# A change to a kernel

A Trainium2 kernel in Tile for eight cores. Each change is traced through the code before it is run; then its result is given, and at the end why.

## The inputs

From the reference program:

~~~python
D_MODEL = 2048
BATCH = 1
SEQ = 256
DEPTH = 2
CTX_LEN = 256
GRID_W = 64
D_MIX = D_MODEL
MLA_HEADS = 8
MLA_NOPE = 128
MLA_ROPE = 64
MLA_V = 128
MLA_W = MLA_HEADS * MLA_V
Q_LORA = 512
KV_LORA = 256
ROPE_THETA = 10000.0
Q_BLOCK = 128
SCALE = (MLA_NOPE + MLA_ROPE) ** -0.5
HY_W = D_MIX - MLA_W
CONV_W = 3
FILT_EMB = 33
FILT_HIDDEN = 64
FILT_TARGET = 1e-2
FILT_FAST_DECAY = 0.3
FILT_SLOW_DECAY = 1.5
EPS = 1e-6
OFF_Q = 0
OFF_KV = OFF_Q + Q_LORA
OFF_KR = OFF_KV + KV_LORA
OFF_GM = OFF_KR + MLA_ROPE
OFF_HY = OFF_GM + MLA_W
OFF_GH = OFF_HY + 3 * HY_W
N_IN = OFF_GH + HY_W
kernel_name = "hymba_mla_hyena_prefix_dit"
F32 = jnp.float32
_drawn_inputs = setup_float32
def setup_float32(seed: int = 0) -> dict:
    key = jax.random.key(0)
    ks = iter(jax.random.split(key, 32))
    def nrm(shape, s):
        return jax.random.normal(next(ks), shape, F32) * s
    def gain(shape):
        return 1.0 + nrm(shape, 0.05)
    return {
        "x": nrm((BATCH, SEQ, D_MODEL), 1.0),
        "c": nrm((BATCH, D_MODEL), 1.0),
        "ctx": nrm((BATCH, CTX_LEN, D_MODEL), 1.0),
        "c_ctx": nrm((D_MODEL,), 1.0),
        "ada_w": nrm((DEPTH, D_MODEL, 3 * D_MODEL), 0.5 * D_MODEL ** -0.5),
        "ada_b": nrm((DEPTH, 3 * D_MODEL), 0.01),
        "pre_g": gain((DEPTH, D_MODEL)),
        "w_in": nrm((DEPTH, D_MODEL, N_IN), D_MODEL ** -0.5),
        "q_norm_g": gain((DEPTH, Q_LORA)),
        "w_uq": nrm((DEPTH, Q_LORA, MLA_HEADS * (MLA_NOPE + MLA_ROPE)), Q_LORA ** -0.5),
        "kv_norm_g": gain((DEPTH, KV_LORA)),
        "w_ukv": nrm((DEPTH, KV_LORA, MLA_HEADS * (MLA_NOPE + MLA_V)), KV_LORA ** -0.5),
        "conv_w": nrm((DEPTH, CONV_W, 3 * HY_W), CONV_W ** -0.5),
        "conv_b": nrm((DEPTH, 3 * HY_W), 0.02),
        "filt_w1": nrm((DEPTH, FILT_EMB, FILT_HIDDEN), FILT_EMB ** -0.5),
        "filt_b1": nrm((DEPTH, FILT_HIDDEN), 0.1),
        "filt_freq": gain((DEPTH, FILT_HIDDEN)),
        "filt_w2": nrm((DEPTH, FILT_HIDDEN, FILT_HIDDEN), FILT_HIDDEN ** -0.5),
        "filt_b2": nrm((DEPTH, FILT_HIDDEN), 0.1),
        "filt_w3": nrm((DEPTH, FILT_HIDDEN, 2 * HY_W), FILT_HIDDEN ** -0.5),
        "hy_D": nrm((DEPTH, HY_W), 1.0),
        "grp_g_mla": gain((DEPTH, MLA_W)),
        "grp_g_hy": gain((DEPTH, HY_W)),
        "w_out": nrm((DEPTH, D_MIX, D_MODEL), D_MIX ** -0.5),
        "post_g": gain((DEPTH, D_MODEL)),
    }
def setup_float32(seed=0):
    import zlib
    import numpy as np
    out = dict(_drawn_inputs(seed))
    spreads = {}
    factors = {'ada_b': 2.745,
     'q_norm_g': 8.0,
     'kv_norm_g': 3.339,
     'conv_b': 5.001,
     'filt_freq': 3.584,
     'grp_g_mla': 3.481,
     'grp_g_hy': 4.139}
    for name, (base, spread) in spreads.items():
        noise = np.random.default_rng([zlib.crc32(name.encode()), seed]).standard_normal(out[name].shape)
        drawn = base * np.exp(spread * noise) if base else spread * noise
        out[name] = __import__('jax').numpy.asarray(drawn.astype(out[name].dtype))
    for name, factor in factors.items():
        out[name] = (out[name] * factor).astype(out[name].dtype)
    return out
def setup_inputs():
    return {k: jnp.asarray(v).astype(jnp.bfloat16) for k, v in setup_float32(0).items()}
~~~

## The kernel

This version passes the check below. Parts that the changes do not touch are left out, as marked.

~~~python
import math
import numpy as np
import ml_dtypes
from concourse import mybir
import concourse.bass as bass
BF = mybir.dt.bfloat16
F32 = mybir.dt.float32
ACTF = mybir.ActivationFunctionType
ALU = mybir.AluOpType
AX = mybir.AxisListType
ALL8 = ("core_a", "core_b", "hbm")
GROUPS = [list(range(8))]
# ... lines 13 to 21 left out
def _constants():
# ... lines 23 to 29 left out
    for r in range(8):
        for l in range(2):
            row = 28 + l * 4 + r if r < 4 else (36 + l * 2 + r - 4 if r < 6 else 43)
# ... lines 33 to 37 left out
    C, S = np.cos(ang), np.sin(ang)
# ... lines 39 to 43 left out
    row = np.repeat(np.arange(rows), 64)
# ... lines 45 to 54 left out
    L = 256
# ... lines 56 to 59 left out
    zT = z.T
# ... lines 61 to 67 left out
def kernel(tc, ins, outs):
# ... lines 69 to 73 left out
    z_d = nc.inline_tensor(z_np, name="const_z")
# ... lines 75 to 77 left out
    with ExitStack() as es:
        pool = es.enter_context(tc.sbuf_pool(name="one", bufs=1))
        wk = es.enter_context(tc.sbuf_pool(name="work", bufs=2))
        psp = es.enter_context(tc.psum_pool(name="ps", bufs=8))
        def ps(shape, dt=F32, name="ps"):
            return psp.tile(shape, dt, name=name, tag="ps")
        def T(shape, dt, name):
            return pool.tile(shape, dt, name=name)
        from contextlib import contextmanager
        class Exchange:
            def __init__(self, cc, dsts):
                self.cc, self.dsts, self.inc = cc, dsts, {}
            def send(self, i, src, **kw):
                self.inc[i] = self.cc.remote_dma_broadcast_einops(self.dsts[i], src, remote_sem=self.cc.sems[i], **kw)
            def wait(self, i):
                self.cc.wait_inc(self.cc.sems[i], self.inc[i], acquire=[self.dsts[i]])
        @contextmanager
        def exchange(dsts):
            with tc.collective(replica_groups=GROUPS, shared_outs=dsts, sems=len(dsts)) as cc:
                yield Exchange(cc, dsts)
        def coll(dst, src, **kw):
            with exchange([dst]) as ex:
                ex.send(0, src, **kw)
                ex.wait(0)
# ... lines 102 to 104 left out
        def bulk(out_ap, in_ap):
            d = sp.dma_start(out=out_ap, in_=in_ap)
            if len(chain) >= 4:
                tc.add_manual_dep(d.ins, chain[-4].ins.name, DEP, reason="throttle")
            if held:
                tc.add_manual_dep(d.ins, held.pop().ins.name, DEP, reason="behind an exchange")
            chain.append(d)
        def hold(ins):
            held[:] = [ins]
# ... lines 114 to 118 left out
        def load_ada(l, m, k):
            t = adat[l, m, k] = wk.tile([128, 8, 256], BF, name=f"ada{l}{m}{k}", tag="ada", bufs=8)
            v = ins["ada_w"][l].rearrange("(h k p) (m g) -> h m p k g", p=128, h=2, m=3)
            bulk(t[:], v[k, m][:, :, feat])
# ... lines 123 to 125 left out
        idn = idt[:]
        prm = T([64, 128], BF, "prm")
        nc.gpsimd.memset(prm[:], 1.0)
        zT = T([33, 256], F32, "zT")
        fw1 = T([33, 2, 64], BF, "fw1")
        fw2 = T([128, 64], BF, "fw2")
        crow = T([10, 256], BF, "crow")
        frow = T([3, 128], BF, "frow")
        xr = T([128, 4, 256], BF, "xr")
        for s, nm in enumerate(("x", "ctx")):
            nc.scalar.dma_start(out=xr[:, 2 * s:2 * s + 2, :], in_=ins[nm][0].rearrange("(t p) f -> p t f", p=128))
            cv = ins["c"][0] if s == 0 else ins["c_ctx"][:]
            nc.scalar.dma_start(out=cst[16 * s:16 * s + 16, :], in_=cv.rearrange("(k p) -> k p", p=128))
        load_ada(0, 1, 0)
        load_ada(0, 1, 1)
        sp.dma_start(out=crow[0:6, :], in_=ins["ada_b"].rearrange("l (m g) -> (l m) g", m=3)[:, feat])
        sp.dma_start(out=crow[6:8, :], in_=ins["pre_g"][:, feat])
        sp.dma_start(out=crow[8:10, :], in_=ins["post_g"][:, feat])
        xs = T([128, 4], F32, "xs")
        junk2 = T([128, 256], BF, "junk2")
        for t in range(2):
            nc.vector.scalar_tensor_tensor(junk2[:], xr[:, t, :], 1.0, xr[:, t, :], ALU.mult, ALU.mult, accum_out=xs[:, t:t + 1])
        junk3 = T([128, 256], BF, "junk3")
        for t in range(2, 4):
            last = nc.scalar.activation(junk3[:], xr[:, t, :], ACTF.Square, accum_out=xs[:, t:t + 1])
        hold(last)
        load_ada(0, 0, 0)
        load_ada(0, 0, 1)
        GCOL = {"lora": 0, "x0": 1856, "x1": 2880, "v": 3904, "gh": 4928, "gm": 832}
        win = {}
        def load_win(l, g, c):
            if c == 0:
                win[l, g] = pool.tile([128, 2, 8, 128], BF, name=f"win{l}{g}", tag=f"win{g}")
            v = ins["w_in"][l].rearrange("(h i c p) n -> c h p i n", p=128, h=2, c=2)
            bulk_cols = bass.ds(pid * 128 + GCOL[g], 128)
            for h in range(2):
                bulk(win[l, g][:, c, h * 4:(h + 1) * 4, :], v[c, h][:, :, bulk_cols])
        load_win(0, "lora", 0)
        load_win(0, "lora", 1)
# ... lines 165 to 169 left out
        def load_small(l):
            a = T([128, 4, 192], BF, f"wuq{l}")
            bulk(a[:], ins["w_uq"][l].rearrange("(k p) n -> p k n", p=128))
            b = T([128, 2, 256], BF, f"wukv{l}")
            bulk(b[:], ins["w_ukv"][l].rearrange("(k p) n -> p k n", p=128))
            wuq[l], wukv[l] = a, b
# ... lines 176 to 182 stand in the diff
        onest = T([128, 128], BF, "onest")
        nc.vector.memset(onest[:], 1.0)
        ones = onest[:]
        cd = T([128, 2688], BF, "cd")
        Fw = cd[:, 0:1024].rearrange("p (a b) -> p a b", a=2)
# ... lines 188 to 192 left out
        def rsq(dst, src, scale):
            m = wk.tile(list(dst.shape), F32, name="rsm", tag=f"rsm{dst.shape[1]}", bufs=3)
            nc.vector.tensor_scalar(m[:], src, scale, EPS, ALU.mult, ALU.add)
# ... lines 196 to 198 left out
        def rsq_act(dst, src, scale):
            m = wk.tile(list(dst.shape), F32, name="rsa", tag=f"rsa{dst.shape[1]}", bufs=3)
            nc.scalar.activation(m[:], src, ACTF.Sqrt, bias=epst[:], scale=scale)
            nc.vector.reciprocal(dst, m[:])
        def load_sqrt():
            m = wk.tile([128, 1], F32, name="rsl", tag="rsl")
            nc.scalar.activation(m[:], epst[:], ACTF.Sqrt)
        def act_copy(dst, src, **kw):
            nc.scalar.activation(dst, src, ACTF.Copy, **kw)
        FP = 520
        A, SH, G, hxg = {}, {}, {}, {}
        sT = T([128, 16, 2], BF, "sT")
        cpar = T([128, 2, 10], F32, "cpar")
        EVERY = dict(repeat="R p f -> S p R f")
        def warm(n):
            pt = ps([128, 512], name="pwarm")
            for _ in range(n):
                nc.tensor.matmul(pt[:], idn, xr[:, 0:2, :].rearrange("p a b -> p (a b)"), start=True, stop=True)
        def silu_c():
            cT = ps([128, 32], BF, "cT")
            nc.tensor.transpose(cT[:], cst[:], idn[0:32, 0:32])
            cth = T([128, 32], F32, "cth")
            nc.scalar.activation(cth[:], cT[:], ACTF.Tanh, scale=0.5)
            csil = T([128, 32], F32, "csil")
            nc.vector.scalar_tensor_tensor(csil[:], cth[:], 1.0, cT[:], ALU.add, ALU.mult)
            nc.vector.tensor_scalar(sT[:].rearrange("p k v -> p v k"), csil[:].rearrange("p (v k) -> p v k", v=2), 0.5, None, ALU.mult)
# ... lines 225 to 238 left out
        def ada_scale(l):
            t = A[l] = T([128, 2, 2], F32, f"A{l}")
            for b, pt in enumerate(ada_acc(l, 1)):
                nc.vector.tensor_scalar(t[:, b], pt[:], cpar[:, b, l * 3 + 1:l * 3 + 2], cpar[:, b, 6 + l:7 + l], ALU.add, ALU.mult)
# ... lines 243 to 250 left out
        def token_rows(r, nm):
            nt = r.shape[1]
            rb = wk.tile([128, nt], BF, name="rb" + nm, tag="rb", bufs=4)
            nc.vector.tensor_copy(rb[:], r)
            pt = ps([128, nt * 128], name="row" + nm)
            for t in range(nt):
                nc.tensor.matmul(pt[:, t * 128:(t + 1) * 128], rb[:, t:t + 1].to_broadcast([128, 128]), idn, start=True, stop=True)
            return pt
        def modulate(l, b, src):
            hl = wk.tile([128, 512], BF, name="hxl", tag="hxl")
            nc.vector.tensor_scalar(hl[:, 0:256], src[:, 0:256], A[l][:, b, 0:1], SH[l][:, b, 0:1], ALU.mult, ALU.add)
            modulate.last = nc.scalar.activation(hl[:, 256:512], src[:, 256:512], ACTF.Identity, bias=SH[l][:, b, 1:2], scale=A[l][:, b, 1:2])
            return hl[:]
# ... lines 264 to 303 left out
        def filt3():
            for l in range(2):
                for t in range(2):
# ... lines 307 to 311 left out
                    nc.vector.tensor_tensor(hs[:, t, l, :], hh[:, 0], hh[:, 1], ALU.add)
                    if t == 0:
                        nc.vector.tensor_tensor(hs[0:1, 0, l, :], hs[0:1, 0, l, :], hyd[:, l, :], ALU.add)
                    nc.vector.tensor_tensor(hd[:, t, l, :], hh[:, 0], hh[:, 1], ALU.subtract)
        def filt4():
            for f in range(4):
                pt = ps([128, 256])
                src = hs if f < 2 else hd
                for t in range(2):
                    nc.tensor.matmul(pt[:], Fw[:, t, f * 128:(f + 1) * 128], src[:, t].rearrange("p l c -> p (l c)"), start=(t == 0), stop=(t == 1))
                act_copy(kf[:, f].rearrange("p l c -> p (l c)"), pt[:], scale=1.0 / 256)
        prmT = T([128, 64], F32, "prmT")
        gg = T([128, 64], F32, "gg")
        lgain = T([128, 2], F32, "lgain")
        def params():
            pt = ps([128, 64], BF)
            nc.tensor.transpose(pt[:], prm[:], idn[0:64, 0:64])
            nc.vector.tensor_copy(prmT[:], pt[:])
            plg = ps([128, 2])
            nc.tensor.matmul(plg[:], prm[:], oh[:], start=True, stop=True)
            nc.vector.tensor_copy(lgain[:], plg[:])
            nc.vector.tensor_scalar(gg[:], prmT[:], 0.5, None, ALU.mult)
        class Layer:
# ... lines 335 to 339 left out
            def proj(self, g, c):
                n = 512 if g == "lora" else self.n
                if c == 0:
                    self.acc[g] = ps([128, n], name="p" + g)
                pt, w = self.acc[g], win[self.l, g]
                for kk in range(8):
                    nc.tensor.matmul(pt[:], w[:, c, kk, :], hxg[self.l, c][:, kk, 0:n],
                                     start=(c == 0 and kk == 0), stop=(c == 1 and kk == 7))
            def tok_sums(self, sq, nt):
                pt = ps([128, nt])
# ... lines 350 to 362 stand in the diff
            def conv(self, g):
                l, pt, m = self.l, self.acc[g], {"x0": 0, "x1": 1, "v": 2}[g]
                col = lambda j: prmT[:, l * 9 + j * 3 + m: l * 9 + j * 3 + m + 1]
                b = prmT[:, 18 + l * 3 + m: 19 + l * 3 + m]
                o = wk.tile([128, self.nseg, 256], BF, name=f"cv{g}", tag=f"cv{g}", bufs=1)
                pv = pt[:].rearrange("p (s t) -> p s t", t=256)
                nc.scalar.activation(o[:].rearrange("p s t -> p (s t)"), pt[:], ACTF.Identity, bias=b, scale=col(1))
                nc.vector.scalar_tensor_tensor(o[:, :, 1:256], pv[:, :, 0:255], col(0), o[:, :, 1:256], ALU.mult, ALU.add)
                nc.vector.scalar_tensor_tensor(o[:, :, 0:255], pv[:, :, 1:256], col(2), o[:, :, 0:255], ALU.mult, ALU.add)
                setattr(self, "c" + g, o)
            def mul_u(self):
                self.u = wk.tile([128, self.n], BF, name="u", tag="u", bufs=1)
                flat = lambda t: t[:].rearrange("p s t -> p (s t)")
                nc.vector.tensor_tensor(self.u[:], flat(self.cx1), flat(self.cv), ALU.mult)
            def u_transpose(self):
                put = ps([128, 2, self.nseg, 128], BF)
                for s in range(self.nseg):
                    for t in range(2):
                        nc.tensor.transpose(put[:, t, s, :], self.u[:, s * 256 + t * 128: s * 256 + (t + 1) * 128], idn)
                self.uT = wk.tile([128, 2, self.nseg, 128], BF, name="uT", tag="uT", bufs=1)
                nc.vector.tensor_copy(self.uT[:], put[:])
            def u_freq(self):
                self.U = wk.tile([128, 4, self.nseg, 128], BF, name="U", tag="U", bufs=1)
                for half in range(2):
                    pU = ps([128, 2, self.nseg, 128])
# ... lines 388 to 392 left out
                    act_copy(self.U[:, half * 2: half * 2 + 2], pU[:])
            def freq_mul(self):
# ... lines 395 to 405 left out
                nc.vector.tensor_tensor(Y[:, 2:4], Y[:, 2:4], tm2[:], ALU.add)
                self.Y = Y
            def y_time(self):
                self.py = ps([128, self.n], name="py")
                for s in range(self.nseg):
                    for f in range(4):
                        nc.tensor.matmul(self.py[:, s * 256:(s + 1) * 256], self.Y[:, f, s, :], Iv[:, f, :], start=(f == 0), stop=(f == 3))
            def gate(self, g):
                pt = self.acc[g]
                th = wk.tile([128, self.n], BF, name="th", tag="th")
                nc.scalar.activation(th[:], pt[:], ACTF.Tanh, scale=0.5)
                sg = wk.tile([128, self.n], BF, name="s" + g, tag="s" + g, bufs=1)
                nc.vector.scalar_tensor_tensor(sg[:], th[:], 1.0, pt[:], ALU.add, ALU.mult)
                setattr(self, "s" + g, sg)
# ... lines 420 to 425 stand in the diff
                self.sent = nc.vector.tensor_copy(y[:, n:n + 2 * nt].bitcast(F32), pt[:])
                return y[:, 0:n + 2 * nt].bitcast(F32)
            def branch_tiles(self, nm):
                y = wk.tile([128, FP], BF, name="y" + nm, tag="y" + nm, bufs=1)
                sq = wk.tile([128, self.n], BF, name="q" + nm, tag="sq")
                return y, sq
            def branch_dst(self, nm):
                t = pool.tile([128, 8, FP], BF, name="yg" + nm, tag={"h": "ygh", "m": "lg"}[nm])
                setattr(self, "g" + nm, t)
                return t[:, :, 0:self.n + self.n // 64].bitcast(F32)
            def branch_rstd(self, nm):
                n, nt = self.n, self.n // 128
                st = getattr(self, "g" + nm)[:, :, n:n + 2 * nt].bitcast(F32).rearrange("p r t -> p t r")
                m = wk.tile([128, nt], F32, name=f"sm{nm}", tag=f"sm{nm}", bufs=1)
                nc.vector.tensor_reduce(m[:], st, AX.X, ALU.add)
# ... lines 441 to 453 stand in the diff
                cs = slice(s * 256, (s + 1) * 256)
# ... lines 455 to 465 stand in the diff
                pz = ps([128, 256], name="pz" + nm)
                for r in range(8):
                    nc.tensor.matmul(pz[:], g[:, r, t * 128:(t + 1) * 128], w[:, r, :], start=(r == 0), stop=(r == 7))
                return pz
            def q_proj(self):
                l, n, lg = self.l, self.n, self.lg
                pqn = ps([128, n], name="pqn")
                for k in range(4):
                    nc.tensor.matmul(pqn[:], wuq[l][:, k, 0:128], lg[:, k, 0:n], start=(k == 0), stop=(k == 3))
                pqr = ps([64, n], name="pqr")
# ... lines 476 to 479 left out
                act_copy(self.qr[:], pqr[:])
                act_copy(self.qn[:], pqn[:])
            def stat_rstd(self, src, nt, width, nm):
                m = wk.tile([128, nt], F32, name=f"sm{nm}", tag=f"sm{nm}", bufs=1)
                nc.vector.tensor_reduce(m[:], src, AX.X, ALU.add)
                r = wk.tile([128, nt], F32, name=f"sr{nm}", tag=f"sr{nm}", bufs=1)
                rsq(r[:], m[:], 1.0 / width)
                return r
            def lora_stats(self):
                st = self.lg[:, :, 512:520].bitcast(F32).rearrange("p r t -> p t r")
                self.rkv = self.stat_rstd(st[:, :, 4:6], 4, 256, "kv")
                self.rq = self.stat_rstd(st[:, :, 0:4], 4, 512, "q")
            def kv_rows(self):
                prk = token_rows(self.rkv[:], "k")
                nc.vector.tensor_scalar(self.rq[:], self.rq[:], SCALE, None, ALU.mult)
                self.rkr = wk.tile([128, 512], BF, name="rkr", tag="row", bufs=2)
                act_copy(self.rkr[:], prk[:])
            def rope(self, dst, src):
                pr = ps([64, 256])
# ... lines 499 to 502 left out
                nc.vector.tensor_tensor(dst, dst, rs[:], ALU.add)
            def rope_k(self):
                lg = self.lg
                self.kr = wk.tile([64, 512], BF, name="kr", tag="kr", bufs=1)
                act_copy(self.kr[:, 256:512], lg[0:64, 6, 256:512])
                self.rope(self.kr[:, 0:256], lg[0:64, 6, 0:256])
            def rope_q(self):
                self.rope(self.qr[:, 0:256], self.qr[:, 0:256])
            def kv_proj(self):
# ... lines 512 to 519 left out
            def kv_scale(self):
                self.kn = wk.tile([128, 512], BF, name="kn", tag="kn", bufs=1)
                nc.vector.tensor_tensor(self.kn[:], self.pkn[:], self.rkr[:], ALU.mult)
                self.vv = wk.tile([128, 4, 128], BF, name="vv", tag="vv", bufs=1)
                for t in range(4):
                    act_copy(self.vv[:, t, :], self.pvv[:, t, :], scale=self.rkv[:, t:t + 1])
            def scores(self, s):
                k0, nk = (0, 512) if s == 0 else (256, 256)
                res = []
                for qt in range(2):
                    qs = slice(s * 256 + qt * 128, s * 256 + (qt + 1) * 128)
                    rc = self.rq[:, s * 2 + qt:s * 2 + qt + 1]
                    pss = ps([128, nk])
# ... lines 533 to 539 left out
                    nc.scalar.activation(pe[:, 0:nk], pss[:], ACTF.Exp, bias=mx[:], scale=rc, accum_out=sm[:])
                    res.append((pe, sm))
                return res
            def softmax_div(self, res):
                dgs = []
                for pe, sm in res:
                    nc.vector.reciprocal(sm[:], sm[:])
                    dg = wk.tile([128, 128], BF, name="dg", tag="dg", bufs=4)
                    nc.vector.tensor_scalar(dg[:], idn, sm[:], None, ALU.mult)
                    dgs.append(dg)
                return dgs
            def attend(self, s, res, dgs, meanwhile=None):
# ... lines 552 to 554 left out
                self.po = ps([128, 256], name="po")
                pT = wk.tile([128, 4, 256], BF, name="pT", tag="pT", bufs=1)
                for kp in range(nk // 256):
                    ptt = ps([128, 2, 256])
# ... lines 559 to 564 left out
                    else:
                        act_copy(pT[:, 2:4, :], ptt[:])
                for kt in range(nk // 128):
                    nc.tensor.matmul(self.po[:], self.vv[:, k0 // 128 + kt, :], pT[:, kt, :], start=(kt == 0), stop=(kt == nk // 128 - 1))
        def accum_sq(dst, src):
            junk = wk.tile([128, 512], BF, name="junk", tag="junk", bufs=1)
            nc.scalar.activation(junk[:, 0:src.shape[1]], src, ACTF.Square, accum_out=dst)
        E = mybir.EngineType
# ... lines 573 to 589 stand in the diff
            nc.vector.tensor_reduce(S0[:], xsg[:].rearrange("p r t -> p t r"), AX.X, ALU.add)
            rsq_act(rx0[:], S0[:], 1.0 / 2048)
            ada_scale(0)
            xn = wk.tile([128, 4, 256], BF, name="xn", tag="U", bufs=1)
            for t in range(4):
                if t < 2:
                    nc.vector.tensor_scalar(xn[:, t, :], xr[:, t, :], rx0[:, t:t + 1], None, ALU.mult)
                else:
                    act_copy(xn[:, t, :], xr[:, t, :], scale=rx0[:, t:t + 1])
            phx = [ps([128, 512], BF, name="phx") for b in range(2)]
            for b in range(2):
                for t in range(4):
                    nc.tensor.transpose(phx[b][:, t * 128:(t + 1) * 128], xn[:, t, b * 128:(b + 1) * 128], idn)
            ada_shift(0)
            for b in range(2):
                hl = wk.tile([128, 512], BF, name="hxl", tag="hxl")
                for v in range(2):
                    vs = slice(v * 256, v * 256 + 256)
                    if b == 0:
                        nc.vector.tensor_scalar(hl[:, vs], phx[b][:, vs], A[0][:, b, v:v + 1], SH[0][:, b, v:v + 1], ALU.mult, ALU.add)
                    else:
                        last = nc.scalar.activation(hl[:, vs], phx[b][:, vs], ACTF.Identity, bias=SH[0][:, b, v:v + 1], scale=A[0][:, b, v:v + 1])
                ex.send(1 + b, hl[:], **EVERY)
            hold(last)
            load_win(0, "x1", 0)
            cw_v = ins["conv_w"].rearrange("l j (m c) -> (l j m) c", m=3)
            cb_v = ins["conv_b"].rearrange("l (m c) -> (l m) c", m=3)
            sp.dma_start(out=prm[0:18, :], in_=cw_v[:, mine])
            sp.dma_start(out=prm[18:24, :], in_=cb_v[:, mine])
            sp.dma_start(out=prm[24:26, :], in_=ins["grp_g_mla"][:, mine])
            sp.dma_start(out=prm[26:28, :], in_=ins["grp_g_hy"][:, mine])
            sp.dma_start(out=prm[28:36, :], in_=ins["q_norm_g"].rearrange("l (k p) -> (l k) p", p=128))
            sp.dma_start(out=prm[36:40, :], in_=ins["kv_norm_g"].rearrange("l (k p) -> (l k) p", p=128))
            sp.dma_start(out=oh[:], in_=oh_d[bass.ds(pid * 64, 64), :])
            w3v = ins["filt_w3"].rearrange("l k (b c) -> (l k) b c", b=2)
            sp.dma_start(out=fw3[:], in_=w3v[:, :, mine])
# ... lines 626 to 645 stand in the diff
                    nc.tensor.transpose(pt[:, t * 128:(t + 1) * 128], xr[:, t, b * 128:(b + 1) * 128], idn)
                act_copy(xT[:, b, :], pt[:])
            filt_prep()
            filt1()
            warm(6)
            L0, L1 = Layer(0), Layer(1)
            L = L0
            ex.wait(1)
# ... lines 654 to 748 stand in the diff
        pst = ps([128, 4, 3])
        for t in range(4):
            ts, sg = slice(t * 128, (t + 1) * 128), t // 2
            for b in range(2):
                nc.tensor.matmul(pst[:, t, 2:3], xzs[b][:, ts], gb[:, b, sg:sg + 1], start=(b == 0), stop=(b == 1))
            for b in range(2):
                nc.tensor.matmul(pst[:, t, 0:2], zqs[b][:, ts], gst[:, b, sg, :], start=(b == 0), stop=(b == 1))
# ... lines 756 to 877 stand in the diff
        fg = [pool.tile([128, 8, 256], BF, name="fg", tag=f"fg{t}") for t in range(2)]
        rp1 = T([128, 2], F32, "rp1")
        s1 = T([128, 2], F32, "s1")
        with exchange([szg[:], fg[0][:], fg[1][:]]) as ex:
            ex.send(0, sz[:], **EVERY)
            for t in range(2):
                nc.vector.tensor_tensor(g[:, t, :], z[:, t, :], G1[:], ALU.mult)
            ex.wait(0)
            nc.vector.tensor_reduce(s1[:], szg[:].rearrange("p r t -> p t r"), AX.X, ALU.add)
            rsq_act(rp1[:], s1[:], 1.0 / 2048)
            for t in range(2):
                nc.vector.scalar_tensor_tensor(fin[:, t, :], g[:, t, :], rp1[:, t:t + 1], x1r[:, t, :], ALU.mult, ALU.add)
                ex.send(1 + t, fin[:, t, :], **EVERY)
            for t in range(2):
                ex.wait(1 + t)
# ... lines 893 to 896 left out
~~~

## The check

Each version is built for the chip and then run in the instruction-level simulator with its race detector on. The run must end, and the outputs must be finite and agree with the reference within bounds. A version can fail by a data race, a semaphore race, a deadlock, NaN or inf, wrong values, a read of memory that it has not written, or a refusal by the build. The simulator fills memory that was never written with NaN and refuses most reads of bytes that still belong to an earlier tile. Tile gives a tile its slot at its first write; tiles of one tag take their slots in the order in which the code first writes them, while other ready work may be reordered; a deadlock over slots is found when the kernel is built. The race detector takes semaphore waits and drains, with what follows from them, as order. Queue order serves between TensorE's matmuls and transposes, except in the row-tile case below; on another engine it does not order a compute instruction's write after an earlier compute instruction's read, whatever the distance. It also counts as data races, when nothing orders them, two engines on one PSUM bank and 32-partition quadrant, reads included; two matmuls from different row tiles of one tiling mode into one bank and quadrant; and two Pool instructions in which different Q7 cores both read or both write the same 16 partitions, the cores being counted from each operand's start partition. A wait on an engine's compute instruction covers its earlier compute instructions. Most reads of SBUF or PSUM bytes last written under another tensor's name are refused, padding included.

## Change 1, to the kernel above

~~~diff
--- before.py
+++ after.py
@@ -176,7 +176,7 @@
         def load_wout(l):
             t = pool.tile([128, 2, 8, 256], BF, name=f"wout{l}", tag=f"wout{l}")
             v = ins["w_out"][l].rearrange("(g h i p) n -> g h p i n", g=2, h=2, p=128)
-            for g in (1, 0):
+            for g in range(2):
                 for h in range(2):
                     bulk(t[:, g, h * 4:(h + 1) * 4, :], v[g, h][:, :, feat])
             wout[l] = t
@@ -350,13 +350,16 @@
                 for t in range(nt):
                     nc.tensor.matmul(pt[:, t:t + 1], sq[:, t * 128:(t + 1) * 128], ones[:, 0:1], start=True, stop=True)
                 return pt
-            def lora_send(self):
+            def lora_prep(self):
                 l, pl = self.l, self.acc["lora"]
                 lst = wk.tile([128, FP], BF, name="lst", tag="lst", bufs=1)
                 lsq = wk.tile([128, 512], BF, name="lsq", tag="sq")
                 nc.scalar.activation(lsq[:], pl[:], ACTF.Square)
                 nc.vector.tensor_scalar(lst[:, 0:512], pl[:], lgain[:, l:l + 1], None, ALU.mult)
-                pt = self.tok_sums(lsq, 4)
+                self.lst, self.lsq = lst, lsq
+            def lora_send(self):
+                lst = self.lst
+                pt = self.tok_sums(self.lsq, 4)
                 nc.vector.tensor_copy(lst[:, 512:520].bitcast(F32), pt[:])
                 self.lg = pool.tile([128, 8, FP], BF, name="lg", tag="lg")
                 coll(self.lg[:].bitcast(F32), lst[:].bitcast(F32), repeat="R p f -> S p R f")
@@ -420,6 +423,8 @@
             def branch_seg(self, y, sq, src, sg, gcol, cs, own):
                 nc.scalar.activation(sq[:, cs], src[:, own], ACTF.Square)
                 nc.vector.scalar_tensor_tensor(y[:, cs], src[:, own], gg[:, gcol:gcol + 1], sg[:, cs], ALU.mult, ALU.mult)
+            def hy_sums(self):
+                self.branch_sums(*self.ht)
             def branch_sums(self, y, sq):
                 n, nt = self.n, self.n // 128
                 pt = self.tok_sums(sq, nt)
@@ -441,13 +446,15 @@
                 r = wk.tile([128, nt], F32, name=f"sr{nm}", tag=f"sr{nm}", bufs=1)
                 rsq_act(r[:], m[:], 1.0 / 1024)
                 return r
+            def hy_raw(self):
+                self.yh = wk.tile([128, self.n], BF, name="yr", tag="yr", bufs=1)
+                nc.vector.tensor_tensor(self.yh[:], self.py[:], self.cx0[:].rearrange("p s t -> p (s t)"), ALU.mult)
+                self.ht = self.branch_tiles("h")
+                nc.scalar.activation(self.ht[1][:], self.yh[:], ACTF.Square)
             def hy_rows(self):
-                yh = wk.tile([128, self.n], BF, name="yr", tag="yr", bufs=1)
-                nc.vector.tensor_tensor(yh[:], self.py[:], self.cx0[:].rearrange("p s t -> p (s t)"), ALU.mult)
-                y, sq = self.branch_tiles("h")
-                whole = slice(0, self.n)
-                self.branch_seg(y, sq, yh, self.sgh, 26 + self.l, whole, whole)
-                return self.branch_sums(y, sq)
+                y, n, l = self.ht[0], self.n, self.l
+                self.sent = nc.vector.scalar_tensor_tensor(y[:, 0:n], self.yh[:], gg[:, 26 + l:27 + l], self.sgh[:], ALU.mult, ALU.mult)
+                return y[:, 0:n + n // 64].bitcast(F32)
             def mla_seg(self, s):
                 if s == 0:
                     self.mt = self.branch_tiles("m")
@@ -455,11 +462,11 @@
                 self.branch_seg(*self.mt, self.po, self.sgm, 24 + self.l, cs, slice(0, 256))
             def mla_rows(self):
                 return self.branch_sums(*self.mt)
-            def out_cols(self, nm, b):
+            def out_cols(self, nm, b, cs=slice(0, 512)):
                 g, w = getattr(self, "g" + nm), wout[self.l][:, 1 if nm == "h" else 0]
-                pz = ps([128, self.n], name="pz" + nm)
+                pz = ps([128, cs.stop - cs.start], name="pz" + nm)
                 for r in range(8):
-                    nc.tensor.matmul(pz[:], w[:, r, b * 128:(b + 1) * 128], g[:, r, 0:self.n], start=(r == 0), stop=(r == 7))
+                    nc.tensor.matmul(pz[:], w[:, r, b * 128:(b + 1) * 128], g[:, r, cs], start=(r == 0), stop=(r == 7))
                 return pz
             def out_toks(self, nm, t):
                 g, w = getattr(self, "g" + nm), wout[self.l][:, 1 if nm == "h" else 0]
@@ -573,17 +580,18 @@
         order = tc.manual_schedule(engines={E.PE, E.DVE, E.Activation, E.Pool})
         es.enter_context(order)
         for i, nm in enumerate(("filt_b1", "filt_b2", "filt_freq")):
-            nc.gpsimd.dma_start(out=frow[i:i + 1, :], in_=ins[nm].rearrange("(o l) h -> o (l h)", o=1))
-        nc.gpsimd.dma_start(out=zT[:], in_=z_d[:])
-        nc.gpsimd.dma_start(out=fw1[:], in_=ins["filt_w1"].rearrange("l k h -> k l h"))
-        nc.gpsimd.dma_start(out=fw2[:], in_=ins["filt_w2"].rearrange("l k h -> (l k) h"))
-        silu_c()
+            silu_c()
         load_sqrt()
         xsg = T([128, 8, 4], F32, "xsg")
         S0 = T([128, 4], F32, "S0")
         rx0 = T([128, 4], F32, "rx0")
         xT = T([128, 2, 512], BF, "xT")
         with exchange([xsg[:], hx_dst(0, 0), hx_dst(0, 1)]) as ex:
+            for i, nm in enumerate(("filt_b1", "filt_b2", "filt_freq")):
+                nc.gpsimd.dma_start(out=frow[i:i + 1, :], in_=ins[nm].rearrange("(o l) h -> o (l h)", o=1))
+            nc.gpsimd.dma_start(out=zT[:], in_=z_d[:])
+            nc.gpsimd.dma_start(out=fw1[:], in_=ins["filt_w1"].rearrange("l k h -> k l h"))
+            nc.gpsimd.dma_start(out=fw2[:], in_=ins["filt_w2"].rearrange("l k h -> (l k) h"))
             ex.send(0, xs[:], **EVERY)
             col_params()
             ex.wait(0)
@@ -626,20 +634,23 @@
             sp.dma_start(out=dec[:].rearrange("p a b c -> p (a b c)"), in_=dd_d[mine, :])
             sp.dma_start(out=hyd[:], in_=ins["hy_D"].rearrange("(o l) c -> o l c", o=1)[:, :, mine])
             load_win(0, "x1", 1)
-            for g in ("v", "x0"):
+            for g in ("v", "gm"):
                 for c in range(2):
                     load_win(0, g, c)
             for i in range(3):
                 w = (1024, 1024, 640)[i]
                 bulk(cd[:, i * 1024:i * 1024 + w], cd_d[:, i * 1024:i * 1024 + w])
             load_small(0)
-            for c in range(2):
-                load_win(0, "gh", c)
-            for c in range(2):
-                load_win(0, "gm", c)
+            for g in ("x0", "gh"):
+                for c in range(2):
+                    load_win(0, g, c)
+            load_wout(0)
             for k in range(2):
                 load_ada(0, 2, k)
-            load_wout(0)
+            for k in range(2):
+                load_ada(1, 1, k)
+            for k in range(2):
+                load_ada(1, 0, k)
             for b in range(2):
                 pt = ps([128, 512], BF)
                 for t in range(4):
@@ -654,95 +665,116 @@
             L.proj("lora", 0)
             filt_prep2()
             filt2()
-            params()
             ex.wait(2)
             L.proj("lora", 1)
-        L.lora_send()
-        L.proj("x1", 0)
-        filt3()
-        L.proj("x1", 1)
-        L.conv("x1")
-        L.proj("v", 0)
-        L.proj("v", 1)
-        L.conv("v")
-        L.mul_u()
-        L.proj("x0", 0)
-        filt4()
-        L.lora_stats()
-        L.proj("x0", 1)
-        L.u_transpose()
-        L.u_freq()
-        L.q_proj()
-        L.kv_proj()
-        L.kv_rows()
-        L.freq_mul()
-        L.proj("gh", 0)
-        L.conv("x0")
-        L.kv_scale()
-        L.rope_q()
-        L.rope_k()
-        L.proj("gh", 1)
-        L.gate("gh")
-        L.y_time()
-        r0 = L.scores(0)
-        with exchange([L.branch_dst("h")]) as ex:
+            params()
+        def body(L):
+            first = L.l == 0
+            L.lora_prep()
+            L.proj("x1", 0)
+            L.lora_send()
+            L.proj("x1", 1)
+            L.conv("x1")
+            if first:
+                filt3()
+            L.proj("v", 0)
+            L.proj("v", 1)
+            L.conv("v")
+            L.mul_u()
             L.proj("gm", 0)
-            ex.send(0, L.hy_rows(), **EVERY)
-            hold(L.sent)
-            for k in range(2):
-                load_ada(1, 1, k)
-            load_win(1, "lora", 0)
-            r1 = L.scores(1)
-            d0 = L.softmax_div(r0)
             L.proj("gm", 1)
-            d1 = L.softmax_div(r1)
-            L.attend(0, r0, d0)
             L.gate("gm")
-            L.attend(1, r1, d1, L.mla_seg)
-            L.mla_seg(1)
-            ex.wait(0)
-        with exchange([L.branch_dst("m")]) as ex:
+            L.lora_stats()
+            L.q_proj()
+            L.kv_proj()
+            L.kv_rows()
+            L.rope_q()
+            L.rope_k()
+            L.kv_scale()
+            L.u_transpose()
+            L.u_freq()
+            if first:
+                filt4()
+            r = [L.scores(0)]
+            L.proj("x0", 0)
+            L.freq_mul()
+            if first:
+                r.append(L.scores(1))
+            L.proj("x0", 1)
+            L.conv("x0")
+            d = [L.softmax_div(q) for q in r]
+            return r, d
+        def branches(L, ex, r, d, mid):
+            L.attend(0, r[0], d[0])
+            L.y_time()
+            L.mla_seg(0)
+            if L.l == 0:
+                L.attend(1, r[1], d[1])
+                L.mla_seg(1)
+            L.proj("gh", 0)
             ex.send(0, L.mla_rows(), **EVERY)
             hold(L.sent)
-            for k in range(2):
-                load_ada(1, 0, k)
-            load_win(1, "lora", 1)
+            mid()
+            L.hy_raw()
+            L.proj("gh", 1)
+            L.hy_sums()
+            L.gate("gh")
+            ex.send(1, L.hy_rows(), **EVERY)
+            hold(L.sent)
+        L = L0
+        r, d = body(L)
+        def more():
+            for c in range(2):
+                load_win(1, "lora", c)
+        with exchange([L.branch_dst("m"), L.branch_dst("h")]) as ex:
+            branches(L, ex, r, d, more)
             load_win(1, "x1", 0)
+            load_win(1, "x1", 1)
+            load_win(1, "v", 0)
+            load_sqrt()
+            ex.wait(0)
+            rm = L.branch_rstd("m")
+            pz = [L.out_cols("m", 0)]
+            prm_ = token_rows(rm[:], "m")
+            rmr = wk.tile([128, 512], BF, name="rmr", tag="row", bufs=2)
+            act_copy(rmr[:], prm_[:])
+            pz.append(L.out_cols("m", 1))
             ada_gate(0)
+            ada_scale(1)
+            zm = []
+            for b in range(2):
+                t = wk.tile([128, 512], BF, name="zm", tag="zh", bufs=2)
+                nc.vector.tensor_tensor(t[:], pz[b][:], rmr[:], ALU.mult)
+                zm.append(t)
             gst = T([128, 2, 2, 2], BF, "gst")
             nc.vector.memset(gst[:], 1.0)
             nc.vector.tensor_tensor(gst[:, :, :, 1], G[0][:], G[0][:], ALU.mult)
             gb = T([128, 2, 2], BF, "gb")
             nc.vector.tensor_copy(gb[:], G[0][:])
-            load_sqrt()
-            rh = L.branch_rstd("h")
-            zh = []
-            pz = [L.out_cols("h", 0)]
-            prh = token_rows(rh[:], "h")
-            rhr = wk.tile([128, 512], BF, name="rhr", tag="row", bufs=2)
-            act_copy(rhr[:], prh[:])
-            pz.append(L.out_cols("h", 1))
-            for b in range(2):
-                t = wk.tile([128, 512], BF, name="zh", tag="zh", bufs=2)
-                nc.vector.tensor_tensor(t[:], pz[b][:], rhr[:], ALU.mult)
-                zh.append(t)
-            ada_scale(1)
-            ex.wait(0)
-        rm = L.branch_rstd("m")
-        zs, zqs, xzs, zgs = [], [], [], []
+            ag = T([128, 2, 2], F32, "ag")
+            nc.vector.tensor_tensor(ag[:], A[1][:], G[0][:], ALU.mult)
+            ax = T([128, 2, 512], BF, "ax")
+            for b in range(2):
+                for v in range(2):
+                    vs = slice(v * 256, v * 256 + 256)
+                    act_copy(ax[:, b, vs], xT[:, b, vs], scale=A[1][:, b, v:v + 1])
+            ex.wait(1)
+        rh = L.branch_rstd("h")
+        zs, zqs, xzs = [], [], []
         for b in range(2):
-            pz = L.out_cols("m", b)
-            if b == 0:
-                prm_ = token_rows(rm[:], "m")
-                rmr = wk.tile([128, 512], BF, name="rmr", tag="row", bufs=2)
-                act_copy(rmr[:], prm_[:])
             z = wk.tile([128, 512], BF, name="z", tag="z", bufs=2)
-            nc.vector.tensor_tensor(z[:], pz[:], rmr[:], ALU.mult)
-            nc.vector.tensor_tensor(z[:], z[:], zh[b][:], ALU.add)
             zq = wk.tile([128, 512], BF, name="zq", tag="zq", bufs=2)
-            nc.scalar.activation(zq[:], z[:], ACTF.Square)
             xz = wk.tile([128, 512], BF, name="xz", tag="xz", bufs=2)
-            nc.vector.tensor_tensor(xz[:], z[:], xT[:, b, :], ALU.mult)
+            for cs in ((slice(0, 512),), (slice(0, 256), slice(256, 512)))[b]:
+                pz = L.out_cols("h", b, cs)
+                if b == 0:
+                    prh = token_rows(rh[:], "h")
+                    rhr = wk.tile([128, 512], BF, name="rhr", tag="row", bufs=2)
+                    act_copy(rhr[:], prh[:])
+                nc.vector.tensor_tensor(z[:, cs], pz[:], rhr[:, cs], ALU.mult)
+                nc.vector.tensor_tensor(z[:, cs], z[:, cs], zm[b][:, cs], ALU.add)
+                nc.scalar.activation(zq[:, cs], z[:, cs], ACTF.Square)
+                nc.vector.tensor_tensor(xz[:, cs], z[:, cs], xT[:, b, cs], ALU.mult)
             zs.append(z)
             zqs.append(zq)
             xzs.append(xz)
@@ -756,122 +788,96 @@
         st_ = T([128, 12], F32, "st")
         sent = nc.vector.tensor_copy(st_[:], pst[:].rearrange("p t q -> p (t q)"))
         stg = T([128, 8, 12], F32, "stg")
-        x1T = T([128, 2, 512], BF, "x1T")
+        x1r = T([128, 2, 256], BF, "x1r")
         with exchange([stg[:], hx_dst(1, 0), hx_dst(1, 1)]) as ex:
             ex.send(0, st_[:], **EVERY)
             hold(sent)
-            load_win(1, "x1", 1)
-            load_win(1, "v", 0)
-            for b in range(2):
-                g = wk.tile([128, 512], BF, name="zg", tag="zg", bufs=2)
-                nc.vector.tensor_scalar(g[:, 0:256], zs[b][:, 0:256], G[0][:, b, 0:1], None, ALU.mult)
-                act_copy(g[:, 256:512], zs[b][:, 256:512], scale=G[0][:, b, 1:2])
-                zgs.append(g)
+            load_win(1, "v", 1)
+            load_win(1, "gm", 0)
+            az = T([128, 2, 512], BF, "az")
+            for b in range(2):
+                nc.vector.tensor_scalar(az[:, b, 0:256], zs[b][:, 0:256], ag[:, b, 0:1], None, ALU.mult)
+                act_copy(az[:, b, 256:512], zs[b][:, 256:512], scale=ag[:, b, 1:2])
             ada_shift(1)
             ex.wait(0)
             sr = T([128, 4, 3], F32, "sr")
             nc.vector.tensor_reduce(sr[:].rearrange("p t q -> p (t q)"), stg[:].rearrange("p r q -> p q r"), AX.X, ALU.add)
             rp = T([128, 4], F32, "rp")
             rsq_act(rp[:], sr[:, :, 0], 1.0 / 2048)
-            prp = token_rows(rp[:], "p")
             t2 = T([128, 4], F32, "t2")
             nc.vector.tensor_tensor(t2[:], sr[:, :, 1], rp[:], ALU.mult)
             nc.vector.scalar_tensor_tensor(t2[:], sr[:, :, 2], 2.0, t2[:], ALU.mult, ALU.add)
             nc.vector.tensor_tensor(t2[:], t2[:], rp[:], ALU.mult)
             nc.vector.tensor_tensor(t2[:], t2[:], S0[:], ALU.add)
-            rx1 = T([128, 4], F32, "rx1")
-            rsq_act(rx1[:], t2[:], 1.0 / 2048)
-            prx = token_rows(rx1[:], "x")
-            rpr = wk.tile([128, 512], BF, name="rpr", tag="row", bufs=2)
-            act_copy(rpr[:], prp[:])
+            rx1 = T([128, 2, 4], F32, "rx1")
+            rsq_act(rx1[:, 0], t2[:], 1.0 / 2048)
+            nc.vector.tensor_tensor(rx1[:, 1], rx1[:, 0], rp[:], ALU.mult)
+            prx = token_rows(rx1[:, 0], "x")
+            prz = token_rows(rx1[:, 1], "z")
+            rxr = wk.tile([128, 512], BF, name="rxr", tag="row", bufs=2)
+            act_copy(rxr[:], prx[:])
+            rzr = wk.tile([128, 512], BF, name="rzr", tag="row", bufs=2)
+            act_copy(rzr[:], prz[:])
             for b in range(2):
                 u = wk.tile([128, 512], BF, name="zr", tag="zh", bufs=2)
-                nc.vector.tensor_tensor(u[:], zgs[b][:], rpr[:], ALU.mult)
-                nc.vector.tensor_tensor(x1T[:, b, :], u[:], xT[:, b, :], ALU.add)
-                v = wk.tile([128, 512], BF, name="xv", tag="z", bufs=2)
-                sent = nc.vector.tensor_tensor(v[:], x1T[:, b, :], prx[:], ALU.mult)
-                ex.send(1 + b, modulate(1, b, v), **EVERY)
-            hold(sent)
-            load_win(1, "v", 1)
-            for c in range(2):
-                load_win(1, "gh", c)
+                nc.vector.tensor_tensor(u[:], ax[:, b], rxr[:], ALU.mult)
+                v = wk.tile([128, 512], BF, name="xv", tag="zq", bufs=2)
+                nc.vector.tensor_tensor(v[:], az[:, b], (prz if b == 0 else rzr)[:], ALU.mult)
+                nc.vector.tensor_tensor(v[:], v[:], u[:], ALU.add)
+                hl = wk.tile([128, 512], BF, name="hxl", tag="hxl")
+                last = nc.vector.tensor_scalar(hl[:, 0:256], v[:, 0:256], SH[1][:, b, 0:1], None, ALU.add)
+                nc.scalar.activation(hl[:, 256:512], v[:, 256:512], ACTF.Identity, bias=SH[1][:, b, 1:2])
+                ex.send(1 + b, hl[:], **EVERY)
+            hold(last)
+            load_win(1, "gm", 1)
             load_small(1)
-            for g in ("x0", "gm"):
+            for g in ("x0", "gh"):
                 for c in range(2):
                     load_win(1, g, c)
-            load_wout(1)
             for k in range(2):
                 load_ada(1, 2, k)
-            for b in range(2):
-                ex.wait(1 + b)
-        L = L1
-        L.proj("lora", 0)
-        L.proj("x1", 0)
-        L.proj("v", 0)
-        L.proj("lora", 1)
-        L.lora_send()
-        L.proj("x1", 1)
-        L.conv("x1")
-        L.proj("v", 1)
-        L.conv("v")
-        L.mul_u()
-        L.proj("gh", 0)
-        L.proj("gh", 1)
-        L.lora_stats()
-        L.q_proj()
-        L.kv_proj()
-        L.u_transpose()
-        L.u_freq()
-        L.kv_rows()
-        L.rope_q()
-        L.rope_k()
-        L.gate("gh")
-        L.kv_scale()
-        L.proj("x0", 0)
-        L.freq_mul()
-        r0 = L.scores(0)
-        L.proj("x0", 1)
-        L.y_time()
-        L.conv("x0")
-        L.proj("gm", 0)
-        with exchange([L.branch_dst("h")]) as ex:
-            d0 = L.softmax_div(r0)
-            L.proj("gm", 1)
-            L.gate("gm")
-            ex.send(0, L.hy_rows(), **EVERY)
-            L.attend(0, r0, d0)
-            L.mla_seg(0)
-            ex.wait(0)
-        x1r = T([128, 2, 256], BF, "x1r")
+            load_wout(1)
+            L = L1
+            prz2 = ps([128, 2, 256], BF)
+            for b in range(2):
+                g = wk.tile([128, 256], BF, name="zg", tag="zg", bufs=2)
+                nc.vector.tensor_scalar(g[:], zs[b][:, 0:256], G[0][:, b, 0:1], None, ALU.mult)
+                for t in range(2):
+                    nc.tensor.transpose(prz2[:, t, b * 128:(b + 1) * 128], g[:, t * 128:(t + 1) * 128], idn)
+            for t in range(2):
+                nc.vector.scalar_tensor_tensor(x1r[:, t, :], prz2[:, t, :], rp[:, t:t + 1], xr[:, t, :], ALU.mult, ALU.add)
+            warm(8)
+            ex.wait(1)
+            L.proj("lora", 0)
+            ex.wait(2)
+            L.proj("lora", 1)
+        r, d = body(L)
         G1 = T([128, 256], BF, "G1")
-        with exchange([L.branch_dst("m")]) as ex:
-            ex.send(0, L.mla_rows(), **EVERY)
-            load_sqrt()
-            rh = L.branch_rstd("h")
-            zh1 = wk.tile([128, 2, 256], BF, name="zh", tag="zh", bufs=2)
-            for t in range(2):
-                pz = L.out_toks("h", t)
-                act_copy(zh1[:, t, :], pz[:], scale=rh[:, t:t + 1])
+        def gate_row():
             ada_gate(1)
-            pt = ps([128, 2, 256], BF)
-            for t in range(2):
-                for b in range(2):
-                    nc.tensor.transpose(pt[:, t, b * 128:(b + 1) * 128], x1T[:, b, t * 128:(t + 1) * 128], idn)
-            act_copy(x1r[:], pt[:])
             prg = ps([128, 2, 128])
             for b in range(2):
                 dg = wk.tile([128, 128], BF, name="dgg", tag="dg", bufs=4)
                 nc.vector.tensor_scalar(dg[:], idn, G[1][:, b, 0:1], None, ALU.mult)
                 nc.tensor.matmul(prg[:, b, :], ones, dg[:], start=True, stop=True)
             act_copy(G1[:], prg[:].rearrange("p b f -> p (b f)"))
+        with exchange([L.branch_dst("m"), L.branch_dst("h")]) as ex:
+            branches(L, ex, r, d, gate_row)
+            load_sqrt()
             ex.wait(0)
-        rm = L.branch_rstd("m")
+            rm = L.branch_rstd("m")
+            zm1 = wk.tile([128, 2, 256], BF, name="zm", tag="zh", bufs=2)
+            for t in range(2):
+                pz = L.out_toks("m", t)
+                act_copy(zm1[:, t, :], pz[:], scale=rm[:, t:t + 1])
+            ex.wait(1)
+        rh = L.branch_rstd("h")
         sz = T([128, 2], F32, "sz")
         z = wk.tile([128, 2, 256], BF, name="z", tag="z", bufs=2)
-        g = wk.tile([128, 2, 256], BF, name="zg", tag="zg", bufs=2)
+        g = wk.tile([128, 2, 256], BF, name="zg2", tag="zg2", bufs=2)
         for t in range(2):
-            pz = L.out_toks("m", t)
-            nc.vector.scalar_tensor_tensor(z[:, t, :], pz[:], rm[:, t:t + 1], zh1[:, t, :], ALU.mult, ALU.add)
+            pz = L.out_toks("h", t)
+            nc.vector.scalar_tensor_tensor(z[:, t, :], pz[:], rh[:, t:t + 1], zm1[:, t, :], ALU.mult, ALU.add)
             accum_sq(sz[:, t:t + 1], z[:, t, :])
         szg = T([128, 8, 2], F32, "szg")
         fin = T([128, 2, 256], BF, "fin")
~~~

### Trace

1. Hunks in order:
 - `load_wout` walks g 0 then 1.
 - `lora_send` splits into `lora_prep` (tags "lst", "sq") and `lora_send`.
 - `hy_rows` splits into `hy_raw`, `hy_sums` and `hy_rows` ("yr", "yh", "sq").
 - `out_cols` gains `cs`.
 - The startup loop now holds `silu_c()`, and the Pool DMAs move into the first exchange.
 - The load order changes (win, wout, "ada" with 8 slots), and `params()` moves.
 - `body` and `branches` replace the straight code, with one exchange of two destinations ("lg", "ygh") per layer.
 - Layer 0's output does m before h. New `ag`, `ax`, `az`, `rx1[128,2,4]`, `prz2`, an earlier `x1r`, and tag "zg2"; `xv` moves to "zq".
 - Layer 1's tail is swapped likewise.

2. Startup loop. `for i, nm in enumerate(...)` now runs `silu_c()` three times. Does the repetition change `sT`? Each trip reads `cst`, writes a fresh `cT` bank, `cth`, `csil`, then `sT` with `0.5*(tanh+1)*c`. No trip reads `sT`, so three identical values land. `cth` and `csil` have one slot each; the second tile's first write follows the last reader of the first in program order, so the slot frees. This is wasted work only.

3. Pool DMAs. `frow`, `zT`, `fw1`, `fw2` are written before `ex.send(0, xs[:])`. The calls they now follow are `silu_c` and `load_sqrt`; as printed, neither reads them. `filt_prep()` and `filt1()` come later in the same exchange. No reader moved ahead of its writer.

4. "ada" slots. Loads traced: (0,1,0), (0,1,1), (0,0,0), (0,0,1) take 4 slots, (0,2,*) makes 6, (1,1,*) makes 8, and (1,0,*) needs a ninth and tenth. Can those come free? `ada_scale(0)` and `ada_shift(0)` stand above the load block, so (0,1,*) and (0,0,*) are already consumed: live are 6. Later (1,2,*) makes at most 8. No cycle.

5. "win" slots (one per group). Layer 1 lora, loaded by `more`, comes after both layer 0 lora projections; x1, v and gm loads come after `body(L0)`, which projects all of them. The x0 and gh loads stand in the statistics exchange, after `branches` ran `L.proj("gh", 1)`. Every new tile is written after the old one's last reader. `held` and `chain` edges point only backwards.

6. `params()` after `L.proj("lora", 1)`: `lgain`, `prmT` and `gg` are first needed in `lora_prep`, `conv` and `mla_seg`, all in or after `body`. It used to follow `filt2()`, so `filt_prep2` and `filt2` could not have relied on it.

7. PSUM count in `body` (8 banks). Lora 1 before `lora_prep`; x1 plus `tok_sums` 2; `pkn`, `pvv`, `prk` or `pr` make 3, freed by `kv_scale`; x0 plus one `pss` 2. In `branches`: `po`, `py`, a `ptt` 3; then `py`, gh, `tok_sums` 3. In layer 1 `gate_row` adds the gate accumulators and `prg` beside `py` and gh; with two accumulators that is at most 5. No shortage on the printed lines.

8. Body dependencies. `filt4` still precedes `freq_mul`, which needs `kf`. `scores(0)` follows `rope_q`, `rope_k` and `kv_scale`. `conv("x0")` precedes `hy_raw`. `gate("gm")` precedes `mla_seg`. "dg" has 4 slots: layer 0 makes 4 before `attend(0)`, layer 1 makes 2, and `gate_row`'s two come after `attend`. Tags of `hs`, `hd`, `kf`, `Y` and `pe` lie in omitted lines, so a sharing of `Y` with `pT` cannot be tested, now that `attend` precedes `y_time`.

9. `hy_rows` bytes. `branch_sums` writes `y[:, n:n+2*nt]`, in layer 0 512:520 and in layer 1 256:260. `hy_rows` writes 0:n, then sends `0:n + n // 64`, which is 0:520 or 0:260. Fully written under one name, and the destination slice has the same width. `sq` is written whole by the Square in `hy_raw` before `hy_sums`. The "sq" tag sees m's tile finished at `mla_rows` before h's.

10. Two destinations in one exchange. `branch_dst("m")` takes the one "lg" slot, whose lora tile was last read in `body` (`q_proj`, `kv_proj`, `rope_k`), before the collective opens. "ygh" in layer 1 was last read by layer 0's `out_cols("h", ...)`. Send 0 and send 1 use `cc.sems[0]` and `cc.sems[1]`, each waited once. `rm` and `out_cols("m")` follow `ex.wait(0)`; `rh` follows `ex.wait(1)`. Neither increment can satisfy the other's wait.

11. Layer 0 output. With b = 0, cs is 0:512; with b = 1 it is 0:256 then 256:512. `rhr` is created at b = 0 and kept; "row" has 2 slots and `rmr` is done. All 512 columns of z, zq and xz are written before `pst`. Tag "zh" holds the two `zm` until then. PSUM: two pz, the gate and scale accumulators, fewer than 8.

12. Algebra. The old value was `rx*A*(x + G*z*rp) + SH`. The new one is `ax*rx + az*(rx*rp) + SH`, with `ax = A*x` and `az = A*G*z`. Equal. `A[1]` is written by `ada_scale(1)` and `G[0]` by `ada_gate(0)` before `ag`. `xv` in "zq" needs the `zqs` released; their last reader is the `pst` matmuls. `zs` stays in "z", read later by `zg`, and no "z" tile is written between.

13. `prz` is read by ScalarE (`act_copy(rzr)`) and by VectorE at b = 0. Could the two reads collide in a bank? The Trainium skill's PSUM page counts read against read as a collision. Tile orders same-bank accesses of two engines within a tensor, and both reads name one tile, so they are serialized. `v = az * prz` has one PSUM input, which is legal.

14. `x1r`. `prz2[:, t, b*128:...]` takes bf16 transposes of 128 even, contiguous elements: each lands at its own address and nothing accumulates. All four quarters are written before `prz2[:, t, :] * rp[:, t] + xr[:, t, :]`. `rp` column t is token block t of x, and `xr` blocks 0 and 1 are x. It matches the old transposed `x1T`.

15. Layer 1 start and tail. `ex.wait(1)` precedes `proj("lora", 0)` and `ex.wait(2)` precedes `proj("lora", 1)`. `body` reads both chunks only afterwards. `G1` is written in `gate_row` during `branches`, before `g = z*G1`. `zm1` pairs weight index 0 with gm, `out_toks("h")` index 1.

16. Space. Gone: `x1T` 2048 B and half of "zg" 1024 B. Added: `ax` 2048, `az` 2048, "zg2" 2048 and small tiles, near 3 KiB net per partition. The total cannot be formed, and growth is small.

17. Weighing. No certain fault was found. The riskiest new access is the pair of reads of `prz`, closed by same-bank serialization within one tensor; the triple `silu_c()` is closed by its being idempotent. What remains is hidden tag sharing around `Y`, `hs` and `kf`, which would be a deadlock. The forecast is a pass.

Verdict before the run: it passes the check (chance of passing: 80 in 100).

### Result

The version passed the check.

## Why change 1 passed

A near version produced NaN or inf:

~~~text
concourse.bass_interp.WorkerFailure: Worker process crashed during simulation: 1 (exit code 1), 2 (exit code 1), 3 (exit code 1), 4 (exit code 1), 5 (exit code 1), 6 (exit code 1), 7 (exit code 1), 8 (exit code 1)
Worker 1 raised bass_rust.NonfiniteError: ps_388 has 256 nan elements, 66.66666666666666%
(The other workers' errors are in this exception's `raised`, and on stderr.)
~~~

From that version to this one:

~~~diff
--- before.py
+++ after.py
@@ -588,5 +588,6 @@
         xT = T([128, 2, 512], BF, "xT")
         with exchange([xsg[:], hx_dst(0, 0), hx_dst(0, 1)]) as ex:
-            nc.gpsimd.dma_start(out=frow[i:i + 1, :], in_=ins[nm].rearrange("(o l) h -> o (l h)", o=1))
+            for i, nm in enumerate(("filt_b1", "filt_b2", "filt_freq")):
+                nc.gpsimd.dma_start(out=frow[i:i + 1, :], in_=ins[nm].rearrange("(o l) h -> o (l h)", o=1))
             nc.gpsimd.dma_start(out=zT[:], in_=z_d[:])
             nc.gpsimd.dma_start(out=fw1[:], in_=ins["filt_w1"].rearrange("l k h -> k l h"))
~~~

`frow` is `T([3, 128], BF, "frow")`, and each DMA fills one row, `frow[i:i + 1, :]`. The startup loop's body is now only `silu_c()`, so the row loads depend on the second `for i, nm in enumerate(("filt_b1", "filt_b2", "filt_freq"))` placed inside the exchange. That loop runs i = 0, 1, 2 and fills all three rows.

The near version lacked this second header but still ran. Python keeps loop variables after a loop ends, so `i` was 2 and `nm` was `"filt_freq"`. One DMA filled row 2, and rows 0 and 1 kept the NaN that the simulator puts in unwritten memory.

The message fits: 256 elements at 66.67% give a tile of 384 = 3 × 128, with two thirds NaN. The tile `ps_388` is likely a [128, 3] transpose of `frow` made in the filter preparation, whose lines are left out.

What decides in this case is the check's NaN fill, together with the code's row index and the likely transpose of `frow`, through which the NaN reached `ps_388`. The repeated `silu_c()` is harmless: no trip changes its input `cst`, and each writes the same `sT`. On a chip the near version would have taken whatever bytes stood in the two rows as the filter biases (not run).

The trace in hindsight. The forecast was right. Step 3 covers the deciding place but only lightly: it lists `frow` among the tiles written and checks that no reader moved ahead, without counting that i = 0, 1, 2 fills rows 0 to 2. Step 2 shows that the three `silu_c()` calls are idempotent. Step 17 ranks the `prz` reads as the riskiest access, while the near version broke at `frow`. The pass settles, for the simulator, the doubt of step 8 about hidden tags around `Y`, `hs` and `kf`, and the space total that step 16 could not form. Steps 3, 7 and 8 leaned on readers or accumulators in left-out lines.

To carry over. When loads that use a loop's variables are moved out of that loop, check that the new place has its own loop header and count the rows written against the tile's shape, because Python's leftover values let a single load pass unnoticed.
